# A change to a kernel

A Trainium2 kernel in raw Bass. Each change is traced through the code before it is run; then its result is given, and at the end why.

## The inputs

From the reference program:

~~~python
D_MODEL = 1024
BATCH = 1
SEQ = 1024
DEPTH = 1
GRID_W = 64
CTX_LEN = 256
H_A = 8
KV_A = 2
G_A = H_A // KV_A
DH_A = 64
WINDOW = 128
BLOCK = 128
BAND = BLOCK + 2 * WINDOW
H_B = 8
NOPE_B = 64
ROPE_B = 32
V_B = 64
Q_RANK = 384
KV_RANK = 256
MLA_SCALE = (NOPE_B + ROPE_B) ** -0.5
W_QA = H_A * DH_A
W_KA = KV_A * DH_A
W_VA = KV_A * DH_A
IN_WIDTHS = (W_QA, W_KA, W_VA, Q_RANK, KV_RANK, ROPE_B)
IN_DIM = sum(IN_WIDTHS)
SPLIT_POINTS = tuple(int(v) for v in np.cumsum(IN_WIDTHS)[:-1])
MIX_DIM = H_A * DH_A + H_B * V_B
N_EXPERTS = 16
CAP_FACTOR = 2
D_FF = 512
ROPE_BASE = 10000.0
EPS = 1e-6
CHUNK = 64
GDN_HEADS = 4
GDN_DK = 128
GDN_DV = 128
GDN_CONV = 4
ATT_HEADS = 8
ATT_DH = 64
ATT_BAND = 9
REL_CLIP = 128
D_FF_2 = 2816
FFN_CONV = 3
KEY_A = GDN_HEADS * GDN_DK
VAL_A = GDN_HEADS * GDN_DV
WIDTH_B = ATT_HEADS * ATT_DH
IN_SIZES = (KEY_A, KEY_A, VAL_A, VAL_A, GDN_HEADS, GDN_HEADS,
            WIDTH_B, WIDTH_B, WIDTH_B, D_MODEL, D_MODEL)
D_IN = sum(IN_SIZES)
def setup_inputs(seed=0):
    out = dict(first_inputs(seed))
    for name, value in second_inputs(seed + 1).items():
        if name != "x":
            out[name + "_2"] = value
    return out
def setup_inputs(seed=0):
    import zlib
    import numpy as np
    out = dict(_drawn_inputs(seed))
    spreads = {}
    factors = {'ctx': 2.696,
     'b_mod': 6.66,
     'norm_attn': 8.0,
     'norm_ffn': 6.896,
     'sink': 8.0,
     'q_norm': 8.0,
     'kv_norm': 8.0,
     'w_q_up': 2.856,
     'norm_mix_w_2': 4.714,
     'gdn_norm_w_2': 7.558,
     'norm_ffn_w_2': 13.36,
     'conv_ffn_b_2': 14.256,
     'norm_final_w_2': 7.48,
     'rel_bias_2': 3.419}
    for name, (base, spread) in spreads.items():
        noise = np.random.default_rng([zlib.crc32(name.encode()), seed]).standard_normal(out[name].shape)
        drawn = base * np.exp(spread * noise) if base else spread * noise
        out[name] = __import__('jax').numpy.asarray(drawn.astype(out[name].dtype))
    for name, factor in factors.items():
        out[name] = (out[name] * factor).astype(out[name].dtype)
    return out
~~~

## The kernel

This version passes the check below. Parts that the changes do not touch are left out, as marked.

~~~python
import numpy as np
import concourse.bass as bass
from concourse import mybir
F32 = mybir.dt.float32
BF16 = mybir.dt.bfloat16
U32 = mybir.dt.uint32
I32 = mybir.dt.int32
ALU = mybir.AluOpType
ACT = mybir.ActivationFunctionType
AX = mybir.AxisListType
P = 128
D = 1024
KD = D // P
SEQ, CTX = 1024, 256
NT, NC = SEQ // P, CTX // P
NK = NT + NC
BANK = 512
EPS = 1e-6
NEG = -1e30
HA, GA_, DA = 8, 4, 64
HB, NOPE, ROPE, VB_ = 8, 64, 32, 64
QKB = NOPE + ROPE
QR, KVR = 384, 256
# ... lines 24 to 26 left out
NE, CAP, FF = 16, 128, 512
KF = FF // P
GH, GDK = 4, 128
CHUNK = 64
HS, DS = 8, 64
LEAD = 512
# ... lines 33 to 36 left out
        self.eng, self.sem, self.n = eng, sem, 0
    def put(self, ins):
        ins.then_inc(self.sem, 1)
        self.n += 1
# ... lines 41 to 48 left out
        self.ps = nc.alloc_psum_tensor("banks", [P, 8 * BANK], F32)
# ... lines 50 to 52 left out
    def sem(self, name):
        self.mine.append(self.nc.alloc_semaphore(name))
        return self.mine[-1]
    def kept_sem(self, name):
        return self.nc.alloc_semaphore(name)
# ... lines 58 to 61 left out
    def area(self, name, at, *shape, dtype=F32, parts=P):
        n = int(np.prod(shape)) * (2 if dtype == BF16 else 4) // 4
        assert at + n <= self.words, (name, at, n, self.words)
        return self.nc.alloc_sbuf_tensor_at(name, [parts, *shape], dtype, offset=self.base + 4 * at)
    def bank(self, b, n=BANK):
        return self.ps[:, BANK * b:BANK * b + n]
# ... lines 68 to 82 left out
        def _(act):
            for i in range(0, len(groups), 2):
                pieces, target, scale, shift = groups[i]
                act.wait_ge(tp, i + 1)
                src = c.ps[0:target.shape[0], BANK * (i % 8):BANK * (i % 8) + P * len(pieces)]
                nc.scalar.activation(target, src, ACT.Identity, scale=1.0 if scale is None else scale,
                                     bias=0.0 if shift is None else shift).then_inc(by_act, 1)
# ... lines 90 to 104 left out
        last = nc.tensor.matmul(out[32 * (q % 4):32 * (q % 4) + 32, :], silu[:, q, :], w[:, q, :], start=q < 4, stop=q >= 4, skip_group_check=True)
# ... lines 106 to 109 left out
    cleared, silu, sums, copied, columns, link, scales = (c.sem(f"mod_{s}") for s in ("cleared", "silu", "sums", "copied", "columns", "link", "scales"))
    squared, rooted, inverted, normed, turned, by_act, by_dve = (
        c.sem(f"rows_{s}") for s in ("squared", "rooted", "inverted", "normed", "turned", "by_act", "by_dve"))
# ... lines 113 to 195 left out
    mm, vec, copied, sq, scaled, sd, rs, link, turn = (c.sem(f"in_{s}") for s in
                                                       ("product", "rotated", "copied", "squares", "scaled", "root", "recip", "banks", "link"))
    squared, rooted, inverted, normed, turned, by_act, by_dve = (
        c.sem(f"late_rows_{s}") for s in ("squared", "rooted", "inverted", "normed", "turned", "by_act", "by_dve"))
# ... lines 200 to 210 left out
    def factors(i):
        t0, n, q = groups[i]
        return (k.scale_a if t0 < NT else k.scale_ac)[:, q:q + 1], k.mod[:, q, t0 // NT:t0 // NT + 1]
# ... lines 214 to 318 left out
            def turned_out(slot):
                i = 2 * slot + 1
                dve.wait_ge(turned, i + 1)
                scale, shift = factors(i)
                nc.vector.tensor_scalar(target(i), bank_of(i), scale, shift, ALU.mult, ALU.add).then_inc(by_dve, 1)
# ... lines 324 to 363 left out
            def turned_out(slot):
                i = 2 * slot
                act.wait_ge(turned, i + 1)
                scale, shift = factors(i)
                nc.scalar.activation(target(i), bank_of(i), ACT.Identity, scale=scale, bias=shift).then_inc(by_act, 1)
# ... lines 369 to 403 left out
    mm, act_done, vec, kr, link = (c.sem(f"up{which}_{s}") for s in ("product", "copied", "rotated", "shared", "link"))
# ... lines 405 to 458 left out
            def _(pool):
                src = k.kr_key[:, :, :].unsqueeze(2).to_broadcast([P, NK, HB, ROPE])
                for t in range(n):
                    nc.gpsimd.tensor_copy(k.b_tok[:, t, :, NOPE:QKB], src[:, t]).then_inc(kr, 1)
                pool.wait_ge(kr, n)
# ... lines 464 to 466 left out
        self.masks, self.sink, self.bias = masks, sink, bias
        self.tiles = len(values[0])
def attend_pairs(c, k, name, pairs, bufs, bias_in=None, before=None):
    nc = c.nc
    scored, apart, negmax, exped, sunk, inverted, evened, turned, out_act, out_dve, mixed, taken, link = (
        c.sem(f"{name}_{s}") for s in ("scored", "apart", "negmax", "exped", "sunk", "inverted", "evened", "turned", "out_act", "out_dve",
                                       "mixed", "taken", "link"))
# ... lines 474 to 488 left out
        at = SET * BANK * (u % 2) + e * second(u) + a
        return c.ps[:, at:at + m]
    def both(u):
        at = SET * BANK * (u % 2)
# ... lines 493 to 506 left out
        at = BANK * (TURN + use_of_piece[g] % 2)
# ... lines 508 to 511 left out
    with nc.Block(no_gpsimd_drain=True) as block:
# ... lines 513 to 577 left out
        def _(dve):
# ... lines 579 to 586 left out
            for s in range(-2, n + 1):
                u = s + 2
                if u < n:
# ... lines 590 to 597 left out
                    else:
# ... lines 599 to 603 left out
                        for e in range(2):
                            step.put(nc.vector.tensor_tensor_reduce(out=pre[:, u % 2, e, 0:m], in0=scores(u, e, 0, m), in1=pair.bias[e],
                                                                    scale=1.0, scalar=NEG, op0=ALU.add, op1=ALU.max,
                                                                    accum_out=st[:, 0, e:e + 1]))
# ... lines 608 to 620 left out
        def _(pool):
            for s, pair in enumerate(pairs):
                m = P * pair.tiles
                pool.wait_ge(inverted, s + 1)
                for e in range(2):
                    nc.gpsimd.tensor_tensor(prob[:, s % 3, e, 0:m], prob[:, s % 3, e, 0:m], col[:, s % 4, 0, e:e + 1].to_broadcast([P, m]),
                                            ALU.mult).then_inc(evened, 1)
        @block.scalar
        def _(act):
            for s in range(-2, n):
# ... lines 631 to 633 left out
                if u < n:
                    pair, st = pairs[u], col[:, u % 4]
                    act.wait_ge(negmax, u + 1)
                    if pair.sink is not None:
                        nc.scalar.activation(st[:, 4, :], st[:, 3, :], ACT.Exp).then_inc(sunk, 1)
                    if u >= 3:
                        act.wait_ge(turned, of_pair[u - 3][-1] + 1)
                    m = P * pair.tiles
# ... lines 642 to 648 stand in the diff
    prob, probT, col = bufs
    n, W, HALF = 2 * len(heads), NK * P, NK // 2
# ... lines 651 to 654 left out
        at = W * (u % 2)
# ... lines 656 to 662 left out
        at = BANK * (TURN + (3 * u + i) % 2)
        return c.ps[:, at:at + P * PART[i][1]]
    def turned_out(eng, u, i):
        if i == 1:
            eng.wait_ge(out_dve, u + 1)
        else:
            eng.wait_ge(out_act, 2 * u + (1 if i == 0 else 2))
    def place(u, i):
# ... lines 671 to 678 stand in the diff
                g = 3 * u + i
                if g >= 2:
                    turned_out(pe, (g - 2) // 3, (g - 2) % 3)
# ... lines 682 to 686 left out
            def mix(p, half):
# ... lines 688 to 694 left out
                for j in range(HALF * half, HALF * half + HALF):
                    for e in range(2):
                        last = nc.tensor.matmul(out[64 * e:64 * e + 64, :], heads[p].values[e][j],
                                                probT[:, p % 2, e, P * j:P * j + P], start=j == 0, stop=j == NK - 1,
                                                skip_group_check=True)
                if half == 1:
                    last.then_inc(mixed, 1)
# ... lines 702 to 749 left out
        def _(act):
            for s in range(-2, n):
# ... lines 752 to 757 left out
                if u < n:
# ... lines 759 to 762 left out
                    nc.scalar.activation(prob[:, u % 3, :], scores(u), ACT.Exp, bias=st[:, 0, u % 2:u % 2 + 1],
                                         accum_out=st[:, 1, u % 2:u % 2 + 1]).then_inc(exped, 1)
# ... lines 765 to 767 left out
def first_attention(c, k, d, upto=99):
    nc = c.nc
    g = lambda t: list(range(t, t + 4))
    F = k.F
# ... lines 772 to 775 left out
    k.junk = k.tmp
    k.w_in_in = [c.sem(f"w_in_in{i}") for i in range(3)]
    k.w_out_in = [c.kept_sem(f"w_out_in{i}") for i in range(2)]
    k.late_in = c.sem("late_constants_in")
    k.tile_in = [c.kept_sem(f"tile_in{t}") for t in range(NK)]
# ... lines 781 to 810 left out
    k.OT = c.area("OT", F + 38832, KD, SEQ)
    bufs = (c.area("prob", F + 30464, 3, 2, 5 * P), c.area("probT", F + 34304, 2, 10 * P), c.area("softmax_columns", F + 36864, 4, 5, 2), None)
# ... lines 813 to 816 left out
    for j in range(4):
        for qt in range(NT):
# ... lines 819 to 834 left out
            pairs.append(Pair([k.qT_a[64 * e:64 * e + 64, j, P * qt:P * qt + P] for e in range(2)], keys,
                              [[k.v_a[:, t, 64 * e:64 * e + 64] for t in tiles] for e in range(2)],
                              k.OT[:, j, P * qt:P * qt + P], masks,
# ... lines 838 to 844 stand in the diff
    transpose_groups(c, "turn_qb", groups, k.ident)
    k.v_b = c.area("v_b", F + 14400, NK, 512)
    project_up(c, k, d, "kv")
    k.kT_b = c.area("kT_b", F + 19520, HB, NK * P, parts=QKB)
    groups = [([k.b_tok[:, t, h, :] for t in ts], k.kT_b[:, h, P * ts[0]:P * ts[0] + P * len(ts)], None, None)
              for ts in ([0, 1, 2, 3], [4, 5, 6, 7], [8, 9]) for h in range(HB)]
    transpose_groups(c, "turn_kb", groups, k.ident)
    bufs = (c.area("prob_b", F + 5440, 3, NK * P), c.area("probT_b", F + 9280, 2, 2, NK * P), c.area("softmax_columns_b", F, 4, 3, 2))
# ... lines 853 to 867 stand in the diff
    x1, xn, h2T, junk, stat = k.x1, k.xn, k.h2T, k.junk, k.stat
    aff, affT, vals, idxs, idxf, rev, cols, sel = k.route
    wg, wu, wd = k.expert_w
# ... lines 871 to 876 stand in the diff
        @block.sync
# ... lines 878 to 897 stand in the diff
            sp.dma_start(wd[1][:, :, :], d["w_down"][1]).then_inc(k.wd_in[1], 16)
            sp.wait_ge(slab_summed, 2)
            sp.wait_ge(y_out, 16 * NT)
            sp.dma_start(wg[2][:, :, :], d["w_gate"][2]).then_inc(k.wg_in[2], 16)
            sp.dma_start(wu[2][:, :, :], d["w_up"][2]).then_inc(k.wg_in[2], 16)
# ... lines 903 to 916 stand in the diff
                if t:
                    pe.wait_ge(h_by_act, t)
                    pe.wait_ge(h_by_dve, t)
                for q in range(KD):
                    last = nc.tensor.transpose(c.ps[:, 4 * BANK + P * q:4 * BANK + P * q + P], xn[:, t % 4, P * q:P * q + P], k.ident[:, :])
                last.then_inc(turned, 1)
            def rate(t):
                pe.wait_ge(h_by_act, t + 1)
                pe.wait_ge(h_by_dve, t + 1)
# ... lines 926 to 929 left out
                for q in range(KD):
                    last = nc.tensor.matmul(rated_rows(t)[32 * (q % 4):32 * (q % 4) + 32, :], k.w_router[:, q, :], h2T[:, t % 2, q, :],
                                            start=q < 4, stop=q >= 4, skip_group_check=True)
                last.then_inc(rated, 1)
            def pick(t):
# ... lines 935 to 954 stand in the diff
            last.then_inc(lists, 1)
# ... lines 956 to 962 stand in the diff
                nc.tensor.matmul(c.bank(2 + i), k.ident[:, :], k.gate_f[:, BANK * i:BANK * i + BANK], start=True, stop=False)
                nc.tensor.matmul(c.bank(2 + i), k.pick_all[:, :], k.gate_part[i][:, :], start=False, stop=True).then_inc(gate_made, 1)
            pe.wait_ge(ranked, 1)
            for i, (at, src) in enumerate(((0, vals), (0, idxf), (32, rev[0]), (32, rev[1]))):
# ... lines 967 to 969 left out
        def _(act):
            def turned_out(t):
                act.wait_ge(turned, t + 1)
                if t >= 2:
                    act.wait_ge(rated, t - 1)
                for q in range(4):
                    last = nc.scalar.activation(h2T[:, t % 2, q, :], c.ps[:, 4 * BANK + P * q:4 * BANK + P * q + P], ACT.Identity,
                                                scale=k.scale_f[:, q:q + 1], bias=k.mod[:, 16 + q, 0:1])
                last.then_inc(h_by_act, 1)
            def exponents(b):
                act.wait_ge(shifted, b + 1)
                a = aff[:, :, 32 * b:32 * b + NE]
                nc.scalar.activation(a, a, ACT.Exp).then_inc(exped, 1)
            def routed_out(t):
                act.wait_ge(rated, t + 1)
# ... lines 985 to 1006 stand in the diff
                act.wait_ge(slab_summed, i + 1)
                nc.scalar.activation(k.gate_part[i][:, :], c.bank(i), ACT.Identity).then_inc(slab_out, 1)
            for i in range(2):
                act.wait_ge(gate_made, i + 1)
                nc.scalar.activation(k.gate_f[:, BANK * i:BANK * i + BANK], c.bank(2 + i), ACT.Identity).then_inc(gate_out, 1)
# ... lines 1012 to 1029 stand in the diff
                    dve.wait_ge(rated, t - 1)
                for q in range(4, 8):
                    last = nc.vector.tensor_scalar(h2T[:, t % 2, q, :], c.ps[:, 4 * BANK + P * q:4 * BANK + P * q + P], k.scale_f[:, q:q + 1],
                                                   k.mod[:, 16 + q, 0:1], ALU.mult, ALU.add)
                last.then_inc(h_by_dve, 1)
            def normed_tile(t):
                dve.wait_ge(rooted, t + 1)
                nc.vector.reciprocal(stat[:, 2, t:t + 1], stat[:, 1, t:t + 1]).then_inc(inverted, 1)
                dve.wait_ge(inverted, t + 1)
# ... lines 1039 to 1041 left out
                nc.vector.tensor_scalar(xn[:, t % 4, :], x1[:, t, :], stat[:, 2, t:t + 1], None, ALU.mult).then_inc(normed, 1)
            def soften(b, part):
                a, s = aff[:, :, 32 * b:32 * b + NE], cols[:, :, 4 * b:4 * b + 4]
                wide = lambda x: x.unsqueeze(2).to_broadcast([P, 4, NE])
                if part == 0:
                    dve.wait_ge(logits, 4 * b + 4)
# ... lines 1048 to 1052 left out
                else:
                    dve.wait_ge(exped, b + 1)
                    step(nc.vector.reduce_sum(s[:, 1, :], a, AX.X))
# ... lines 1056 to 1084 stand in the diff
            step(nc.vector.tensor_copy(idxf[0:NE, :], idxs[0:NE, :]))
            dve.sem_inc(ranked, 1)
            dve.wait_ge(listed, 4)
# ... lines 1088 to 1095 left out
def experts(c, k, d):
# ... lines 1097 to 1101 left out
    wg, wu, wd = k.expert_w
    with nc.Block(no_gpsimd_drain=True) as block:
        @block.sync
        def _(sp):
            sp.dma_start(k.norm_rows[:, :], d["norm_final"]).then_inc(k.norm_rows_in, 16)
            for e in range(3, NE):
                sp.wait_ge(s["hidden"], e - 2)
                sp.dma_start(wg[e % 3][:, :, :], d["w_gate"][e]).then_inc(k.wg_in[e % 3], 16)
# ... lines 1110 to 1221 left out
                nc.vector.tensor_tensor(h[:, :], c.bank(3), act_out[:, :], ALU.mult).then_inc(s["gated"], 1)
# ... lines 1223 to 1227 left out
def join_blocks(c, k, d, loads, x, xw, junk, stat, hT, w_z, w_ba, ring, ring_in, ba_rows, z, w_v, T, T3):
    nc = c.nc
    squared, weighed, weighed_sq, rooted, inverted, scaled, passed, rooted2, inverted2, normed, turned, by_act, by_dve = (
        c.sem(f"join_{s}") for s in ("squared", "weighed", "weighed_squared", "rooted", "inverted", "scaled", "passed", "rooted2", "inverted2",
                                     "normed", "turned", "by_act", "by_dve"))
    x_out, mix_in = [c.sem(f"x2_out{i}") for i in range(NT)], c.sem("norm_mix_in")
    rows_summed, ba_made, ba_out, ba_picked = c.sem("z_rows_summed"), c.sem("ba_made"), c.sem("ba_out"), c.sem("ba_picked")
    product, copied, gated, stored = (c.sem(f"z_{s}") for s in ("product", "copied", "weighed", "stored"))
    B11, B12, B21, B22 = (hT[:, 4 * a:4 * a + 4, BANK * b:BANK * b + BANK] for a in range(2) for b in range(2))
    with nc.Block(no_gpsimd_drain=True) as block:
# ... lines 1238 to 1262 left out
            def roots(t):
                act.wait_ge(squared, t + 1)
                nc.scalar.activation(stat[:, 1, t:t + 1], stat[:, 0, t:t + 1], ACT.Sqrt, bias=k.eps[:, 0:1]).then_inc(rooted, 1)
# ... lines 1266 to 1268 left out
            def turned_out(t):
                act.wait_ge(turned, t + 1)
                for q in range(4):
                    last = nc.scalar.activation(hT[:, q, P * t:P * t + P], turned_at(t, q), ACT.Identity, scale=k.norm_mix[:, q:q + 1])
                last.then_inc(by_act, 1)
# ... lines 1274 to 1319 left out
            def turned_out(t):
                dve.wait_ge(turned, t + 1)
                if t == 0:
                    dve.wait_ge(mix_in, 16)
                for q in range(4, KD):
                    last = nc.vector.tensor_scalar(hT[:, q, P * t:P * t + P], turned_at(t, q), k.norm_mix[:, q:q + 1], None, ALU.mult)
                last.then_inc(by_dve, 1)
# ... lines 1327 to 1354 left out
        def _(pe):
            def turn(t):
# ... lines 1357 to 1396 left out
def first_experts(c, k, d):
    nc, F = c.nc, k.F
    k.x1 = c.area("x1", F + 9216, NT, D)
    k.xn = c.area("xn", F + 17408, 4, D)
    k.h2T = c.area("h2T", F + 21504, 2, KD, P)
    at = F + 23552
    k.route = (c.area("aff", at, 4, 32 + NE), c.area("affT", at + 192, BANK, parts=32 + NE), c.area("top_vals", at + 704, CAP, parts=32 + NE),
               c.area("top_idx", at + 832, CAP, dtype=U32, parts=32 + NE), c.area("top_idx_f", at + 960, CAP, parts=32 + NE),
               [c.area(f"turned_back{i}", at + 1088 + 128 * i, CAP, parts=32 + NE) for i in range(2)], c.area("route_cols", at + 1344, 3, NT),
               c.area("pairs", at + 1368, 6, NE))
    k.w_router, k.rated, k.pick16 = c.area("w_router", at + 1464, KD, 32), c.area("rated_rows", at + 1720, 2, P), c.area("pick16", at + 1976, NE)
# ... lines 1408 to 1413 stand in the diff
    k.y_dram = nc.dram_tensor("expert_sums", (SEQ, D), F32).ap()
    k.norm_rows_in = c.kept_sem("norm_rows_in")
    k.wg_in, k.wd_in = [c.sem(f"wg_in{i}") for i in range(3)], [c.sem(f"wd_in{i}") for i in range(3)]
# ... lines 1417 to 1425 left out
    k.w_z, k.w_z_in = c.area("w_z", F + 5680, KD, 512), c.kept_sem("w_z_in")
# ... lines 1427 to 1434 left out
class Filler:
# ... lines 1436 to 1438 left out
        self.product, self.copied = c.sem("side_product"), c.sem("side_copied")
# ... lines 1440 to 1443 left out
        at = max(self.points.values(), default=0)
# ... lines 1445 to 1447 left out
    def multiply(self, pe, key):
        nc = self.c.nc
        while self.n < self.points[key]:
            f, half, q = self.n // 16, self.n // 8 % 2, self.n % 8
# ... lines 1452 to 1462 left out
    def copy_out(self, act, key):
        nc = self.c.nc
        while 8 * (self.out + 1) <= self.points[key]:
            u = self.out
            f, half = u // 2, u % 2
# ... lines 1468 to 1483 left out
def delta_features(c, k, d, hT, w, w_in, qv, kT, v_tile, acc, u, sq, T, T3, S, part, rows, w_v):
    nc = c.nc
    rows_out, picked = c.sem("feat_rows_out"), c.sem("feat_picked")
    made, w_summed, first_out, corner_out, combined, tapped, conv, ready, squared, summed = (
        c.sem(f"feat_{s}") for s in ("product", "w_summed", "first_out", "corner_out", "combined", "tapped", "convolved", "ready", "squared",
                                     "summed"))
    K, N, H = 4, 6, BANK
    B11, B21, B22 = (hT[:, 4 * a:4 * a + 4, H * b:H * b + H] for a, b in ((0, 0), (1, 0), (1, 1)))
    T1, T2, T4 = (T[:, i, :, :] for i in range(3))
    BANK_OF = {1: 0, 6: 1, 7: 2, 2: 0, 5: 3, 3: 4, 4: 5}
    FREED = (None, 1, 2, 4, 5, 6)
    ORDER = (1, 6, 7, 2, 5, 3, 4)
# ... lines 1496 to 1503 left out
        flat, at = qv[:, :, :, :, :].rearrange("p h t r n -> p (h t r n)"), 2 * P * (NT * h + t0) - CHUNK
        last = 2 * P * (NT * h + NT - 1) + CHUNK
# ... lines 1506 to 1512 left out
    def factors(f, m):
        return {1: (block_of(f, 0, 0), B11), 2: (block_of(f, 0, 1), B21), 3: (sum_of(f, 2), B22), 4: (block_of(f, 1, 1), T4),
                5: (sum_of(f, 0), T1), 6: (sum_of(f, 1), T2), 7: (block_of(f, 1, 0), T3[:, :, :])}[m]
# ... lines 1516 to 1518 left out
        at = (2 * f + g) * K + K - 1 - j
# ... lines 1520 to 1522 left out
        def _(sp):
            for f in range(2, N):
                sp.wait_ge(made, 7 * (f - 1))
                sp.dma_start(w[f % 2][:, :, :], d["w_feat"][f]).then_inc(w_in[f % 2], 16)
# ... lines 1527 to 1650 left out
def delta_tokens(c, k, d, hT, w_v, v, qv, kT, v_tile, kd, kbg, vb, rows, fill):
    nc = c.nc
    rows_link = c.sem("first_rows_link")
    linear, exped, logged, gated, sums, exponents, scaled = (c.sem(f"gates_{s}") for s in ("linear", "exp", "log", "gate", "sums", "exponents",
                                                                                          "scaled"))
    copied, turned, used, stored, link = (c.sem(f"tokens_{s}") for s in ("copied", "turned", "used", "stored", "link"))
    product = k.v_made
    G = k.gates
    T = NT * GH
# ... lines 1660 to 1665 left out
        def _(sp):
            for f in range(2):
                fill.load_weights(sp, f)
            for t in range(NT):
                sp.wait_ge(copied, t + 1)
                sp.dma_start(k.v_dram[t], v[:, t, :]).then_inc(stored, 16)
            sp.wait_ge(stored, 16 * NT)
# ... lines 1673 to 1700 left out
        def _(pool):
            step = Chain(pool, rows_link)
            pool.wait_ge(exponents, 1)
            decay_rows(nc, k, step, *rows, 0)
            decay_rows(nc, k, step, *rows, 1)
# ... lines 1706 to 1772 left out
    spread, made, exps, exps_q, paired, at, placed, masked, one, base, t1, t1_out, z, sub, fin, uv_out, wt_out, link = (
        c.sem(f"inv_{s}") for s in ("spread", "made", "decay", "decay_q", "paired", "rows", "placed", "masked", "first", "base", "t1", "t1_out",
                                    "z", "sub", "final", "uv_out", "wt_out", "link"))
# ... lines 1776 to 1778 left out
    def bank(t, b, n=W):
        return c.bank(3 * (t % 2) + b, n)
# ... lines 1781 to 1796 left out
        def _(sp):
            for r in range(2):
                sp.dma_start(k.gates[C * r:C * r + C, G_IN, :], k.gates[C - C * r:2 * C - C * r, G_Q, :]).then_inc(gates_turned, 16)
            for f in range(5):
                fill.load_weights(sp, f + 2)
                fill.store(sp, f)
# ... lines 1803 to 1941 left out
def delta_scan(c, k, qv, kd, PT, UV, S, Sg, Us, o, tq, z, fill, gates_turned):
    nc = c.nc
    wq, us, ku, st, sg, ot, link = (c.sem(f"scan_{s}") for s in ("wq", "u", "ku", "state", "decayed", "out", "link"))
    N = SEQ // CHUNK
# ... lines 1946 to 1948 left out
        def _(sp):
            for t in range(NT):
                for r in range(2):
                    sp.dma_start(z[CHUNK * r:CHUNK * r + CHUNK, t], k.z_dram[t, CHUNK - CHUNK * r:2 * CHUNK - CHUNK * r]).then_inc(k.z_in, 16)
            fill.load_weights(sp, 7)
            fill.store(sp, 5)
# ... lines 1955 to 1975 left out
        def _(act):
            fill.copy_out(act, ("scan", N - 1))
# ... lines 1978 to 2005 left out
def gated_norm(c, k, o, z, tmp, cols, oaT, loads, fill):
    nc = c.nc
    sums, rooted, link, made, turned, out = (c.sem(f"gnorm_{s}") for s in ("sums", "root", "link", "made", "turned", "out"))
    T = NT * GH
# ... lines 2010 to 2012 left out
        def _(sp):
            for i in range(2):
                sp.wait_ge(fill.stored[i], 16 * 3)
            for f in range(6):
                sp.dma_start(fill.qkT[:, f, :], k.qk_dram[f]).then_inc(fill.loaded, 16)
            for dst, src, s in loads:
                sp.dma_start(dst, src).then_inc(s, 16)
# ... lines 2020 to 2057 left out
def mix_branches(c, k, d, hT, aT, bT, big, small, S, T, Ta, Tb, part, pr, sig, w_o, x, slot, xn, norm_row, stat, junk, hT3, ffn_w, WT, copies):
    nc = c.nc
    G, N = 8, 16
    s_in = [c.sem(f"branch_s_in{i}") for i in range(2)]
    made, rows_summed, w_summed, first_out, corner_out, combined, opened, scaled, mixed = (
        c.sem(f"branch_{s}") for s in ("product", "rows_summed", "w_summed", "first_out", "corner_out", "combined", "opened", "scaled", "mixed"))
    w_o_in, row_in = [c.sem(f"w_out_2_in{i}") for i in range(2)], c.sem("norm_row_in")
    w_o_summed, t_summed, made_o, copied_o, added = (c.sem(f"out_{s}") for s in ("w_summed", "t_summed", "product", "copied", "added"))
    squared, rooted, inverted, normed, turned, by_act, by_dve, stored = (
        c.sem(f"x3_{s}") for s in ("squared", "rooted", "inverted", "normed", "turned", "by_act", "by_dve", "stored"))
    H = BANK
    BANK_OF = {1: 0, 6: 1, 7: 2, 2: 0, 5: 3, 3: 4, 4: 5}
    FREED = (None, 1, 2, 4, 5, 6)
    ORDER = (1, 6, 7, 2, 5, 3, 4)
# ... lines 2072 to 2077 left out
    def row_sums(g):
        return [(T if g < G else Ta if g < 12 else Tb)[:, i, :, :] for i in range(3)]
# ... lines 2080 to 2095 left out
    def factors(g, m):
        B11, B12, B21, B22 = blocks(g)
        T1, T2, T4 = row_sums(g)
        return {1: (block_of(g, 0, 0), B11), 2: (block_of(g, 0, 1), B21), 3: (sum_of(g, 2), B22), 4: (block_of(g, 1, 1), T4),
                5: (sum_of(g, 0), T1), 6: (sum_of(g, 1), T2), 7: (block_of(g, 1, 0), B12)}[m]
    def ready(g, m):
        return 7 * g + ORDER.index(m) + 1
    PAIRS, USED = NT // 2, 10
# ... lines 2104 to 2263 left out
            def turned_out(n):
                t = TILES[n]
                act.wait_ge(turned, n + 1)
                nc.scalar.activation(hT3[:, 0:4, P * t:P * t + P], c.bank(4).rearrange("p (q n) -> p q n", q=4), ACT.Identity).then_inc(by_act, 1)
# ... lines 2268 to 2320 left out
            def add(g, f):
                at = 2 * (g - 12) + f
                dve.wait_ge(scaled, 2 * (g - G) + f + 1)
                nc.vector.tensor_tensor(sig[:, at, :], sig[:, at, :], sig[:, 8 + at, :], ALU.add).then_inc(mixed, 1)
# ... lines 2325 to 2335 left out
            def turned_out(n):
                t = TILES[n]
                dve.wait_ge(turned, n + 1)
                nc.vector.tensor_copy(hT3[:, 4:8, P * t:P * t + P], c.bank(5).rearrange("p (q n) -> p q n", q=4)).then_inc(by_dve, 1)
# ... lines 2340 to 2421 left out
def ffn_up(c, k, d, hT, raw, L1, L2, X2, act, acc, u, corners, T, part, chain, down):
    nc = c.nc
    NP, H, Q, ENDING, SUMMED, RING = NF2 // 2, BANK, BANK // 2, 4, 6, 8
# ... lines 2425 to 2445 left out
    def added(p, m, n):
        return COMBINED * p + ADDED_AT[m] + n
# ... lines 2448 to 2937 left out
    def put(name, *shape, dtype=F32):
        n = int(np.prod(shape)) * (2 if dtype == BF16 else 4) // 4
        t = c.area("s_" + name, at[0], *shape, dtype=dtype)
        at[0] += -(-n // 8) * 8
        return t
# ... lines 2943 to 3009 left out
        def _(pe):
            pe.wait_ge(fill.loaded, 16 * 6)
            pe.wait_ge(h_in[0], 16 * NT)
# ... lines 3013 to 3113 left out
    def put(name, *shape, dtype=F32, parts=P):
        n = int(np.prod(shape)) * (2 if dtype == BF16 else 4) // 4
        t = c.area(name, at[0], *shape, dtype=dtype, parts=parts)
        at[0] += -(-n // 8) * 8
        return t
# ... lines 3119 to 3226 left out
~~~

## The check

Each version is built for the chip and then run in the instruction-level simulator with its race detector on. The run must end, and the outputs must be finite and agree with the reference within bounds. A version can fail by a data race, a semaphore race, a deadlock, NaN or inf, wrong values, a read of memory that it has not written, or a refusal by the build. The simulator fills memory that was never written with NaN and refuses most reads of bytes that still belong to an earlier tile.

## Change 1, to the kernel above

~~~diff
--- before.py
+++ after.py
@@ -642,7 +642,7 @@
                     for e in range(2):
                         nc.scalar.activation(prob[:, u % 3, e, 0:m], scores(u, e, 0, m) if pre is None else pre[:, u % 2, e, 0:m],
                                              ACT.Exp, bias=st[:, 1, e:e + 1], accum_out=st[:, 2, e:e + 1]).then_inc(exped, 1)
-def attend_latent(c, k, name, heads, bufs, before=None):
+def attend_latent(c, k, name, heads, bufs, d):
     nc = c.nc
     scored, negmax, exped, evened, turned, out_act, out_dve, mixed, taken, link = (
         c.sem(f"{name}_{s}") for s in ("scored", "negmax", "exped", "evened", "turned", "out_act", "out_dve", "mixed", "taken", "link"))
@@ -671,8 +671,19 @@
         a, m = PART[i]
         return probT[:, (u // 2) % 2, u % 2, P * a:P * (a + m)]
     with nc.Block(no_gpsimd_drain=True) as block:
-        if before is not None:
-            block.sync(before)
+        @block.sync
+        def _(sp):
+            sp.dma_start(k.w_out[0], d["w_out"][0]).then_inc(k.w_out_in[0], 16)
+            sp.wait_ge(mixed, n // 4)
+            sp.dma_start(k.w_out[1], d["w_out"][1]).then_inc(k.w_out_in[1], 16)
+        @block.gpsimd
+        def _(pool):
+            for half in range(2):
+                pool.wait_ge(k.w_out_in[half], 16)
+                row = k.gate_a[:, BANK * half:BANK * half + BANK].unsqueeze(1).to_broadcast([P, 2, BANK])
+                for q in range(0, KD, 2):
+                    w = k.w_out[half][:, q:q + 2, :]
+                    nc.gpsimd.tensor_tensor(w, w, row, ALU.mult).then_inc(k.w_out_gated, 1)
         @block.tensor
         def _(pe):
             def turn(u, i):
@@ -838,7 +849,8 @@
                               k.sink[:, :].rearrange("p (e j) -> p j e", e=2)[:, j, :]))
     attend_pairs(c, k, "window", pairs, bufs, before=up_weights)
     k.b_tok = c.area("b_tok", F + 6720, NK, HB, QKB)
-    k.qT_b = c.area("qT_b", F + 30464, HB, SEQ, parts=QKB)
+    qT_and_w = c.area("qT_b_and_w_out", F + 30464, HB, SEQ)
+    k.qT_b = qT_and_w[0:QKB, :, :]
     project_up(c, k, d, "q")
     groups = [([k.b_tok[:, t, h, :] for t in g(t0)], k.qT_b[:, h, P * t0:P * t0 + BANK], QKB ** -0.5, None)
               for t0 in (0, 4) for h in range(HB)]
@@ -853,15 +865,15 @@
     heads = [Pair([k.qT_b[:, 2 * i + e, P * qt:P * qt + P] for e in range(2)], [k.kT_b[:, 2 * i + e, :] for e in range(2)],
                   [[k.v_b[:, t, 64 * (2 * i + e):64 * (2 * i + e) + 64] for t in range(NK)] for e in range(2)],
                   k.OT[:, 4 + i, P * qt:P * qt + P]) for i in range(HB // 2) for qt in range(NT)]
-    k.w_out = [c.area("w_out0", F + 1024, KD, BANK), c.area("w_out1", F + 5120, KD, BANK)]
-    def out_weights(sp):
-        sp.dma_start(k.w_out[0][:, :, :], d["w_out"][0]).then_inc(k.w_out_in[0], 16)
-    attend_latent(c, k, "latent", heads, bufs, before=out_weights)
+    k.w_out = [c.area("w_out0", F + 1024, KD, BANK)[:, :, :],
+               qT_and_w[:, 0:HB // 2, :].rearrange("p h n -> p (h n)").rearrange("p (q n) -> p q n", n=BANK)]
+    k.w_out_gated = c.kept_sem("w_out_gated")
+    attend_latent(c, k, "latent", heads, bufs, d)
 def mix_and_route(c, k, d):
     nc = c.nc
-    product, gated, summed, squared, rooted, inverted, normed, turned, h_by_act, h_by_dve, logits = (
-        c.sem(f"mix_{s}") for s in ("product", "gated", "summed", "squared", "rooted", "inverted", "normed", "turned", "h_by_act", "h_by_dve",
-                                    "logits"))
+    product, first_out, combined, w_summed, rows_summed, squared, rooted, inverted, normed, turned, h_by_act, h_by_dve, logits = (
+        c.sem(f"mix_{s}") for s in ("product", "first_out", "combined", "w_summed", "rows_summed", "squared", "rooted", "inverted", "normed",
+                                    "turned", "h_by_act", "h_by_dve", "logits"))
     shifted, exped, soft, lists, ranked, listed, link = (
         c.sem(f"route_{s}") for s in ("shifted", "exped", "soft", "lists", "ranked", "listed", "link"))
     xn_out, y_out, router_in = [c.sem(f"xn_out{i}") for i in range(4)], c.sem("x1_out"), c.sem("router_in")
@@ -871,6 +883,24 @@
     rated, rows_out = c.sem("route_rated"), c.sem("route_rows_out")
     slab_in, slab_summed, slab_out, gate_made, gate_out = (c.sem(f"gate_f_{s}") for s in ("slab_in", "summed", "copied", "made", "out"))
     NR = CAP // 8
+    NPAIR, ORDER, COMBINED = NT // 2, (1, 2, 6, 5, 3, 7, 4), 10
+    BANK_OF = {1: 0, 2: 0, 6: 1, 5: 2, 3: 3, 7: 1, 4: 3}
+    B11, B12, B21, B22 = (k.w_out[half][:, 4 * low:4 * low + 4, :] for low in range(2) for half in range(2))
+    T1, T2, T4 = k.mix_T12[:, 0], k.mix_T12[:, 1], k.mix_T4[:, :, :]
+    def rows_of(t, low):
+        return k.OT[:, 4 * low:4 * low + 4, P * t:P * t + P]
+    def row_sums(p, i):
+        return k.mix_S[:, p % 2, i]
+    def factors(p, m):
+        a, b = 2 * p, 2 * p + 1
+        return {1: (rows_of(a, 0), B11), 2: (rows_of(a, 1), B21), 3: (row_sums(p, 2), B22), 4: (rows_of(b, 1), T4),
+                5: (row_sums(p, 0), T1), 6: (row_sums(p, 1), T2), 7: (rows_of(b, 0), B12)}[m]
+    def made(p, m):
+        return 7 * p + ORDER.index(m) + 1
+    def added(p, n):
+        return COMBINED * p + n
+    def complete(t):
+        return added(t // 2, 5 if t % 2 == 0 else 10)
     def rated_rows(t):
         return c.bank(7 - t // 4)[:, BANK // 2 + P * (t % 2):BANK // 2 + P * (t % 2) + P]
     with nc.Block(no_gpsimd_drain=True) as block:
@@ -878,20 +908,23 @@
         def _(sp):
             for t in range(NT):
                 sp.dma_start(x1[:, t, :], d["x"][0, P * t:P * t + P, :]).then_inc(k.tile_in[t], 16)
-            sp.dma_start(k.w_out[1][:, :, :], d["w_out"][1]).then_inc(k.w_out_in[1], 16)
             sp.dma_start(k.w_router[:, :, :], d["w_router"]).then_inc(router_in, 16)
             sp.dma_start(k.pick16[:, :], d["pick16"]).then_inc(router_in, 16)
-            sp.dma_start(wg[0][:, :, :], d["w_gate"][0]).then_inc(k.wg_in[0], 16)
-            sp.dma_start(wu[0][:, :, :], d["w_up"][0]).then_inc(k.wg_in[0], 16)
-            sp.dma_start(wd[0][:, :, :], d["w_down"][0]).then_inc(k.wd_in[0], 16)
-            sp.wait_ge(product, NT)
-            sp.dma_start(k.gate_slab[0][:, :, :], d["w_mod"][10]).then_inc(slab_in, 16)
-            for t in range(NT):
+            def rows_out_of(t):
                 sp.wait_ge(normed, t + 1)
                 sp.dma_start(k.xn_dram[P * t:P * t + P, :], xn[:, t % 4, :]).then_inc(xn_out[t % 4], 16)
                 sp.dma_start(k.y_dram[P * t:P * t + P, :], x1[:, t, :]).then_inc(y_out, 16)
-            sp.wait_ge(product, 2 * NT)
-            sp.dma_start(k.gate_slab[1][:, :, :], d["w_mod"][11]).then_inc(slab_in, 16)
+            for t in range(NT - 2):
+                rows_out_of(t)
+            sp.wait_ge(product, 7 * NPAIR)
+            for i in range(2):
+                sp.dma_start(k.gate_slab[i][:, :, :], d["w_mod"][10 + i]).then_inc(slab_in, 16)
+            sp.wait_ge(combined, COMBINED * NPAIR)
+            sp.dma_start(wg[0][:, :, :], d["w_gate"][0]).then_inc(k.wg_in[0], 16)
+            for t in range(NT - 2, NT):
+                rows_out_of(t)
+            sp.dma_start(wu[0][:, :, :], d["w_up"][0]).then_inc(k.wg_in[0], 16)
+            sp.dma_start(wd[0][:, :, :], d["w_down"][0]).then_inc(k.wd_in[0], 16)
             sp.dma_start(wg[1][:, :, :], d["w_gate"][1]).then_inc(k.wg_in[1], 16)
             sp.dma_start(wu[1][:, :, :], d["w_up"][1]).then_inc(k.wg_in[1], 16)
             sp.wait_ge(slab_summed, 1)
@@ -903,14 +936,37 @@
             sp.dma_start(wd[2][:, :, :], d["w_down"][2]).then_inc(k.wd_in[2], 16)
             for i in range(4):
                 sp.wait_ge(xn_out[i], 16 * (NT // 4))
+        @block.gpsimd
+        def _(pool):
+            pool.wait_ge(k.w_out_gated, KD)
+            for p in range(NPAIR):
+                n, a, b = 4 * p, 2 * p, 2 * p + 1
+                if p >= 2:
+                    pool.wait_ge(product, 7 * (p - 1))
+                nc.gpsimd.tensor_tensor(row_sums(p, 0), rows_of(b, 0), rows_of(b, 1), ALU.add).then_inc(rows_summed, 1)
+                pool.wait_ge(rows_summed, n + 1)
+                nc.gpsimd.tensor_tensor(row_sums(p, 1), row_sums(p, 0), rows_of(a, 0), ALU.subtract).then_inc(rows_summed, 1)
+                nc.gpsimd.tensor_tensor(rows_of(b, 0), rows_of(a, 0), rows_of(b, 0), ALU.subtract).then_inc(rows_summed, 1)
+                pool.wait_ge(rows_summed, n + 2)
+                nc.gpsimd.tensor_tensor(row_sums(p, 2), rows_of(a, 1), row_sums(p, 1), ALU.subtract).then_inc(rows_summed, 1)
+            pool.wait_ge(rows_summed, 4 * NPAIR)
         @block.tensor
         def _(pe):
-            def mix(half, t):
-                i = NT * half + t
-                if i >= 4:
-                    pe.wait_ge(gated, i - 3)
-                for q in range(KD):
-                    last = nc.tensor.matmul(c.bank(i % 4), k.OT[:, q, P * t:P * t + P], k.w_out[half][:, q, :], start=q == 0, stop=q == KD - 1)
+            def mix(p, m):
+                if m == 2:
+                    pe.wait_ge(first_out, p + 1)
+                elif m in (7, 4):
+                    pe.wait_ge(combined, added(p, {7: 2, 4: 5}[m]))
+                elif p:
+                    pe.wait_ge(combined, added(p - 1, {1: 1, 6: 6, 5: 8, 3: 10}[m]))
+                if m in (5, 6, 7, 3):
+                    pe.wait_ge(rows_summed, 4 * p + {5: 1, 6: 2, 7: 3, 3: 4}[m])
+                if m in (5, 6, 7, 4):
+                    pe.wait_ge(w_summed, {5: 1, 6: 2, 7: 3, 4: 4}[m])
+                x, w = factors(p, m)
+                for q in range(4):
+                    last = nc.tensor.matmul(c.bank(BANK_OF[m]), x[:, q, :], w[:, q, :], start=q == 0 and m != 2, stop=q == 3,
+                                            skip_group_check=True)
                 last.then_inc(product, 1)
             def turn(t):
                 pe.wait_ge(normed, t + 1)
@@ -935,20 +991,35 @@
                 pe.wait_ge(rows_out, t + 1)
                 nc.tensor.matmul(c.bank(6 + t // 4)[:, NE * (t % 4):NE * (t % 4) + NE], k.rated[:, t % 2, :], k.pick16[:, :], start=True, stop=True,
                                  skip_group_check=True).then_inc(logits, 1)
-            pe.wait_ge(k.w_out_in[0], 16)
-            for t in range(NT):
-                mix(0, t)
-            pe.wait_ge(k.w_out_in[1], 16)
-            pe.wait_ge(router_in, 32)
-            for t in range(NT + 3):
-                if t < NT:
-                    mix(1, t)
-                if 0 <= t - 3 < NT:
-                    pick(t - 3)
-                if 0 <= t - 1 < NT:
-                    turn(t - 1)
-                if 0 <= t - 2 < NT:
-                    rate(t - 2)
+            pe.wait_ge(k.w_out_gated, KD)
+            for p in range(NPAIR):
+                mix(p, 1)
+                if p:
+                    turn(2 * p - 2)
+                mix(p, 2)
+                mix(p, 6)
+                if p:
+                    turn(2 * p - 1)
+                mix(p, 5)
+                if p == 1:
+                    pe.wait_ge(router_in, 32)
+                if p:
+                    rate(2 * p - 2)
+                mix(p, 3)
+                if p:
+                    rate(2 * p - 1)
+                mix(p, 7)
+                if p:
+                    pick(2 * p - 2)
+                mix(p, 4)
+                if p:
+                    pick(2 * p - 1)
+            turn(NT - 2)
+            turn(NT - 1)
+            rate(NT - 2)
+            pick(NT - 2)
+            rate(NT - 1)
+            pick(NT - 1)
             pe.wait_ge(soft, 2)
             for j in range(4):
                 last = nc.tensor.transpose(c.ps[0:32 + NE, 6 * BANK + P * j:6 * BANK + P * j + P], aff[:, j, :], k.ident[:, :])
@@ -956,7 +1027,7 @@
             for i in range(2):
                 pe.wait_ge(slab_in, 16 * (i + 1))
                 if i == 0:
-                    pe.wait_ge(summed, 2 * NT)
+                    pe.wait_ge(combined, COMBINED * NPAIR)
                 mod_sums(nc, c.bank(i), k.silu_c, k.gate_slab[i]).then_inc(slab_summed, 1)
             for i in range(2):
                 pe.wait_ge(slab_out, i + 1)
@@ -985,22 +1056,29 @@
                 if t >= 2:
                     act.wait_ge(logits, t - 1)
                 nc.scalar.activation(k.rated[:, t % 2, :], rated_rows(t), ACT.Identity).then_inc(rows_out, 1)
-            for t in range(NT + 1):
+            def roots(t):
+                act.wait_ge(combined, complete(t))
                 if t:
-                    turned_out(t - 1)
-                if t >= 2:
-                    routed_out(t - 2)
-                if t < NT:
-                    act.wait_ge(summed, NT + t + 1)
-                    if t:
-                        act.wait_ge(squared, t)
-                    nc.scalar.activation(junk[:, :], x1[:, t, :], ACT.Square, scale=D ** -0.5, accum_out=stat[:, 0, t:t + 1]).then_inc(squared, 1)
-                    act.wait_ge(squared, t + 1)
-                    nc.scalar.activation(stat[:, 1, t:t + 1], stat[:, 0, t:t + 1], ACT.Sqrt, bias=k.eps[:, 0:1]).then_inc(rooted, 1)
-                if t == 6:
-                    exponents(0)
-                if t == 7:
-                    nc.scalar.activation(cols[:, 2, 0:1], k.eps[:, 0:1], ACT.Exp)
+                    act.wait_ge(squared, t)
+                nc.scalar.activation(junk[:, :], x1[:, t, :], ACT.Square, scale=D ** -0.5, accum_out=stat[:, 0, t:t + 1]).then_inc(squared, 1)
+                act.wait_ge(squared, t + 1)
+                nc.scalar.activation(stat[:, 1, t:t + 1], stat[:, 0, t:t + 1], ACT.Sqrt, bias=k.eps[:, 0:1]).then_inc(rooted, 1)
+            for p in range(NPAIR):
+                act.wait_ge(product, made(p, 1))
+                if p >= 2:
+                    act.wait_ge(combined, added(p - 2, 9))
+                nc.scalar.activation(k.mix_part[:, p % 2, :], c.bank(0), ACT.Identity).then_inc(first_out, 1)
+                if p:
+                    turned_out(2 * p - 2)
+                    turned_out(2 * p - 1)
+                    routed_out(2 * p - 2)
+                    routed_out(2 * p - 1)
+                roots(2 * p)
+                roots(2 * p + 1)
+            turned_out(NT - 2)
+            exponents(0)
+            turned_out(NT - 1)
+            routed_out(NT - 2)
             routed_out(NT - 1)
             exponents(1)
             for i in range(2):
@@ -1012,18 +1090,9 @@
         @block.vector
         def _(dve):
             step = Chain(dve, link)
-            def mixed(half, t):
-                i = NT * half + t
-                at = slice(BANK * half, BANK * half + BANK)
-                tmp = k.tmp[:, BANK * (i % 2):BANK * (i % 2) + BANK]
-                if half == 0:
-                    dve.wait_ge(k.tile_in[t], 16 * 2)
-                dve.wait_ge(product, i + 1)
-                if i >= 2:
-                    dve.wait_ge(summed, i - 1)
-                nc.vector.tensor_tensor(tmp, c.bank(i % 4), k.gate_a[:, at], ALU.mult).then_inc(gated, 1)
-                dve.wait_ge(gated, i + 1)
-                nc.vector.tensor_tensor(x1[:, t, at], tmp, x1[:, t, at], ALU.add).then_inc(summed, 1)
+            def add(out, x, y, op, after):
+                dve.wait_ge(combined, after)
+                nc.vector.tensor_tensor(out, x, y, op).then_inc(combined, 1)
             def turned_out(t):
                 dve.wait_ge(turned, t + 1)
                 if t >= 2:
@@ -1056,29 +1125,56 @@
                     step(nc.vector.reciprocal(s[:, 1, :], s[:, 1, :]))
                     nc.vector.tensor_tensor(a, a, wide(s[:, 1, :]), ALU.mult).then_inc(soft, 1)
             step(nc.vector.memset(aff[:, :, :], 0.0))
-            for t in range(NT):
-                mixed(0, t)
-            for t in range(NT + 1):
-                if t < NT:
-                    mixed(1, t)
-                if t:
-                    turned_out(t - 1)
-                if t < NT:
-                    normed_tile(t)
-                if t == 6:
+            dve.wait_ge(k.w_out_gated, KD)
+            nc.vector.tensor_tensor(T1, B12, B11, ALU.subtract).then_inc(w_summed, 1)
+            dve.wait_ge(w_summed, 1)
+            nc.vector.tensor_tensor(T2, B22, T1, ALU.subtract).then_inc(w_summed, 1)
+            nc.vector.tensor_tensor(B12, B22, B12, ALU.subtract).then_inc(w_summed, 1)
+            dve.wait_ge(w_summed, 2)
+            nc.vector.tensor_tensor(T4, T2, B21, ALU.subtract).then_inc(w_summed, 1)
+            low, high = slice(0, BANK), slice(BANK, D)
+            for p in range(NPAIR):
+                a, b, part = x1[:, 2 * p, :], x1[:, 2 * p + 1, :], k.mix_part[:, p % 2, :]
+                if p:
+                    turned_out(2 * p - 2)
+                dve.wait_ge(k.tile_in[2 * p], 16 * 2)
+                dve.wait_ge(product, made(p, 2))
+                nc.vector.tensor_tensor(a[:, low], a[:, low], c.bank(0), ALU.add).then_inc(combined, 1)
+                dve.wait_ge(first_out, p + 1)
+                dve.wait_ge(product, made(p, 6))
+                nc.vector.tensor_tensor(part, part, c.bank(1), ALU.add).then_inc(combined, 1)
+                if p:
+                    turned_out(2 * p - 1)
+                add(a[:, high], a[:, high], part, ALU.add, added(p, 2))
+                dve.wait_ge(product, made(p, 5))
+                add(a[:, high], a[:, high], c.bank(2), ALU.add, added(p, 3))
+                if p == NPAIR - 1:
                     soften(0, 0)
-                if t == 7:
-                    soften(0, 1)
+                dve.wait_ge(product, made(p, 3))
+                add(a[:, high], a[:, high], c.bank(3), ALU.add, added(p, 4))
+                normed_tile(2 * p)
+                dve.wait_ge(product, made(p, 7))
+                add(part, part, c.bank(1), ALU.add, added(p, 3))
+                dve.wait_ge(k.tile_in[2 * p + 1], 16 * 2)
+                add(b[:, high], b[:, high], part, ALU.add, added(p, 6))
+                add(b[:, high], b[:, high], c.bank(2), ALU.add, added(p, 7))
+                add(b[:, low], b[:, low], part, ALU.add, added(p, 6))
+                dve.wait_ge(product, made(p, 4))
+                add(b[:, low], b[:, low], c.bank(3), ALU.subtract, added(p, 9))
+                if p == NPAIR - 1:
+                    turned_out(NT - 2)
+                normed_tile(2 * p + 1)
+            turned_out(NT - 1)
+            soften(0, 1)
             soften(1, 0)
             soften(1, 1)
             dve.wait_ge(lists, 1)
-            step(nc.vector.tensor_copy(affT[:, :], c.bank(6)[0:32 + NE, :]))
             for r in range(NR):
-                top = vals[:, 8 * r:8 * r + 8]
-                step(nc.vector.max(top, affT[:, :]))
-                step.put(nc.vector.max_index(idxs[:, 8 * r:8 * r + 8], top, affT[:, :]))
+                top, left = vals[:, 8 * r:8 * r + 8], affT[:, :] if r else c.bank(6)[0:32 + NE, :]
+                step(nc.vector.max(top, left))
+                step.put(nc.vector.max_index(idxs[:, 8 * r:8 * r + 8], top, left))
                 if r < NR - 1:
-                    step(nc.vector.match_replace(affT[:, :], top, affT[:, :], -1.0))
+                    step(nc.vector.match_replace(affT[:, :], top, left, -1.0))
             step.wait()
             step.put(nc.vector.tensor_copy(rev[0][32:32 + NE, :], vals[32:32 + NE, ::-1]))
             step.put(nc.vector.tensor_copy(rev[1][32:32 + NE, :], idxs[32:32 + NE, ::-1]))
@@ -1408,6 +1504,8 @@
     k.junk = c.area("route_junk", k.rope_at, D)
     k.gate_slab, k.gate_part = [c.area(f"gate_slab{i}", F + a, KD, BANK) for i, a in enumerate((1024, 5120))], [c.area("gate_part0", k.silu_rows_at + 392, BANK),
                                                                                                          c.area("gate_part1", k.rope_at + D, BANK)]
+    k.mix_T12, k.mix_T4 = c.area("w_out_sums", F + 5120, 2, 4, BANK), c.area("w_out_sums4", F + 25600, 4, BANK)
+    k.mix_S, k.mix_part = c.area("OT_sums", F + 34560, 2, 3, 4, P), c.area("mix_part", F + 27648, 2, BANK)
     k.valT = c.area("valT", F + 37888, NE)
     k.idxT = c.area("idxT", F + 37904, NE, dtype=U32)
     k.xn_dram = nc.dram_tensor("xn_rows", (SEQ, D), F32).ap()
~~~

### Trace

1. Hunks in order.
- `attend_latent`: `before` gives way to a sync body loading `w_out[0]` and, after `mixed >= n//4`, `w_out[1]`; a Pool body scales both by `gate_a`, incrementing `w_out_gated`.
- `first_attention`: `qT_b` becomes partitions 0 to 95 of a 128-partition area; `w_out[1]` moves onto its heads 0 to 3.
- `mix_and_route` names: new semaphores, a seven-product scheme, banks 0 to 3.
- sync: `w_out[1]` load gone, slab and expert loads moved.
- Pool: row sums into `mix_S`, and in place into `OT`.
- PE, ACT, DVE: loops now run per pair; the first top-8 round reads bank 6 directly.
- `first_experts`: `mix_T12`, `mix_T4`, `mix_S`, `mix_part`.

2. Does the `w_out[1]` load overwrite live queries? `heads` has 4*8 = 32 pairs, so n = 64 and n//4 = 16. Pairs 0 to 15 have i = 0, 1, so they read heads 0 to 3. `mixed` rises once per pair, after its second half; a pair's scores feed its mix, so at 16 those heads are no longer read. Bytes: F+30464 to F+34560 is 4096 words = 8*512. Later pairs use heads 4 to 7, from F+34560. This closes.

3. Gating count: per half q = 0, 2, 4, 6, so 4+4 = 8 = KD. PE and Pool in the next block each begin with `wait_ge(k.w_out_gated, KD)`, DVE has it before its first read of the weights, and the semaphore is kept. Pool waits for the full 16 of each load. Operands are SBUF, shape [P,2,512], legal on Pool. `gate_a` was already alive for the later mix. Whether lines 702 to 749 also hold a Pool body is not printed; the latent list has no `inverted` semaphore such as the window's Pool body waits on, so nothing printed points to one.

4. Algebra, with A11, A12 the halves of a and A21, A22 those of b. S1=A21+A22, S2=S1-A11, S3=A11-A21 (in A21's place), S4=A12-S2; T1=B12-B11, T2=B22-T1, T3=B22-B12 (in B12's place), T4=T2-B21. DVE forms a.low += P1+P2, a.high += P1+P6+P5+P3, b.high += P1+P6+P7+P5, b.low += P1+P6+P7-P4. These are Winograd's identities, and B11..B22 unpack low-major with half inner, as needed. The gate multiplies output columns, so scaling weights beforehand is equivalent. Values agree.

5. In-place writes. Pool waits `rows_summed >= n+1` before S2 and S3, so S1 has finished reading A21. S4 waits n+2: can S3's increment meet it instead of S2's? Each Q7 core works in order and completion needs all eight, so S2 completes first. DVE is likewise FIFO for `w_summed >= 2`. PE reads S3 and T3 only for m=7, after counts 4p+3 and 3. `mix_S` reuse at p=2 waits `product >= 7`, all of pair 0; p=3 waits 14.

6. Banks. DVE increments per pair: 1 a.low, 2 part+P6, 3, 4, 5 a.high, 6 part+P7, 7, 8 b.high, 9, 10 b.low. Bank 0: P1, copied under `first_out`, then P2 with start False adds on set bits; next P1 waits `added(p-1,1)`. Bank 1: P7 waits 2, next P6 waits 6. Bank 2: P5 waits the prior 8. Bank 3: P4 waits 5, next P3 waits the prior 10. `mix_part` slot p%2 is rewritten after `added(p-2,9)`, its last reader. Each `add` waits for the operand it needs (2,3,4,3,6,7,6,9). No overlap on banks 0 to 3.

7. Loop by hand. p=0: PE m=1, ACT copies, m=2, 6, 5, 3, 7, 4; ACT `roots(0)` at combined 5, `roots(1)` at 10; DVE `normed_tile(0)` after its fifth add. p=1: PE m=1 waits combined 1, `turn(0)` waits normed 1, m=2 waits `first_out` 2, m=6, `turn(1)`. DVE does `turned_out(0)` first and `turned_out(1)` after count 12, whose P6 precedes `turn(1)` on PE. `rate(0)`, m=3, `rate(1)`, m=7, `pick(0)`, m=4, `pick(1)`; ACT's routed copies wait rated 1 and 2, both reached before the picks. p=2 has the same shape, with `turned_out(2)` waiting rated 1, reached at p=1. No cycle.

8. Last trip, bank 6. `rate(4)` writes bank 6 while `soften(0,0)` reads logits 0 to 3 there: ordered? The deciding waits would be in lines left out. The old order also needed `rate(4)` kept from that read. If `rate(4)` waits for the softmax shift, is there a cycle? DVE reaches `soften(0,0)` after product `made(3,5)`, issued before `rate(4)`, and before waiting `made(3,3)`. No cycle shows on the printed lines. Similarly `rate(2p-1)` no longer follows `pick(2p-2)`, which used to guarantee that ACT had left the shared bank; the wait in 926 to 929 is unseen. The rated columns are disjoint (t%2), so bytes do not clash; only a bank overlap stays open, with all of `mix(p,3)` between.

9. Tail: `turn(6)`, `turn(7)`, `rate(6)`, `pick(6)`, `rate(7)`, `pick(7)`. ACT: `turned_out(6)`, exponents, `turned_out(7)` (rated 6, already reached), `routed_out(6)`, `routed_out(7)`. DVE: `turned_out(6)`, `normed_tile(7)`, `turned_out(7)`, soften. `turn(7)` waits normed 8; `roots(7)` precedes ACT's `turned_out(6)`. Closes.

10. Areas. `mix_T12` F+5120 to 9216, ending at `x1`; `mix_T4` F+25600 to 27648, after the route data ending at F+25544; `mix_part` to F+28672; `w_out[1]` to F+34560; `mix_S` to F+37632, below `valT` at F+37888. Slabs over `w_out[0]` and `mix_T12` wait `product >= 28`, after every PE read and, through PE's waits, every DVE sum. `wg[0]` waits combined 40, after the last use of `mix_part`; `wu[0]` and `wd[0]` follow. Expert addresses are not printed.

11. `slab_in`: both slab loads are now issued back to back, and PE waits 16, then 32. The Trainium skill warns that two DMAs in flight on one semaphore can meet the lower count together. Does the change create this? Before, the second load waited for `product` and `normed`, never for `slab_in`, so the loads were never ordered by a semaphore. The change only narrows their spacing. The hazard stays open and depends on how the detector treats two loads from one queue.

12. sync: `rows_out_of(0..5)` need normed 6; then product 28 and combined 40, neither of which needs tile 6 or 7 stored. `xn` slots 2 and 3 were stored at t=2, 3. No deadlock.

13. Top-8: `max`, `max_index` and `match_replace` each take one PSUM tensor, legal on DVE; PE touches bank 6 only before `lists`, and its printed work after it is in banks 0 to 3 until `ranked`. `affT` is first written by round 0's `match_replace` and read from round 1.

14. Weighing: algebra, counts, aliases and loops close. Open are `slab_in` (a possible C) and the rated bank overlap (a possible B), neither certain. The riskiest new access is the load over `qT_b`, closed by `sp.wait_ge(mixed, n // 4)`. The forecast is a pass.

Verdict before the run: it passes the check (chance of passing: 70 in 100).

### Result

The version failed with a data race.

~~~text
PsumBankConflict: PSUM bank conflict (core 0): Activation READ(banks) and the earlier PE WRITE(banks) both use PSUM bank 7, partitions 0-31, and nothing orders them: the earlier instruction is PE instruction #3181 and engine Activation is only synchronized with PE instructions through #3172.
Prior Instruction I-7645 :  PE Matmult out=[dt.float32@banks_set+3968:[[4096, 32], [1, 128]]] in=[dt.float32@h2T_7416_set+1536:[[2048, 128], [1, 128]], dt.float32@w_router_7426_set+128:[[256, 128], [1, 32]]] start_tensor_calc=False stop_tensor_calc=True tile_size=(128, 32) tile_position=(0, 0) 
Current Instruction I-7958 : ACT Activation wait:S[route_rated]>=1 out=[dt.float32@rated_rows_7427_set:[[256, 128], [1, 128]]] in=[dt.float32@banks_set+3840:[[4096, 128], [1, 128]], 0, 1, 0] func=ActivationFunctionType.Identity  update:S[route_rows_out]++1
~~~

## Trying a fix

Step 8 left this bank overlap open. PE #3181 is `rate(1)` at 3968, q = 4; ACT reads `rated_rows(0)` at 3840, both in bank 7. `rate` must wait for the previous `rows_out`, which also covers `rate(3)`, `rate(5)` and `rate(7)`.

~~~diff
--- before.py
+++ after.py
@@ -978,4 +978,6 @@
                 last.then_inc(turned, 1)
             def rate(t):
+                if t:
+                    pe.wait_ge(rows_out, t)
                 pe.wait_ge(h_by_act, t + 1)
                 pe.wait_ge(h_by_dve, t + 1)
~~~

`rate(t)` now starts after ACT has copied row tile t-1 out, so no odd tile meets that read. No cycle appears: `routed_out(2p-2)` needs `turn(2p-1)` and `rate(2p-2)`, both earlier on PE, and older picks. Later `rows_out` increments need later `rated` counts, so they follow the wait. Left open are bank 6 between `soften(0, 0)` and `rate(4)`, resting on left-out lines, and the two slab loads on `slab_in`. A pass is likely. Chance of passing: 82 in 100.

The patched version failed with a semaphore race.

~~~text
SemaphoreRace: PE (I-7910) waits for semaphore $147 gate_f_slab_in >= 16, which can be met by SP (I-7481) (incremented it to 16) and also by SP (I-7482) (incremented it to 32): on hardware the wait may pass after either.
~~~

### A second try, on top of the first

The bank 7 conflict is gone; another fault that it hid now shows. PE waits for `gate_f_slab_in` at 16, and two SP loads, I-7481 and I-7482, raise it to 16 and to 32. Step 11 left this open. The change placed both `gate_slab` loads in one loop after `sp.wait_ge(product, 7 * NPAIR)`, with nothing between them. Each load counts 16, its packets may spread over engines that finish apart, and nothing orders the second load's increments after PE's first wait or after the first load's. Parts of both can then make the first 16, with slab 0 incomplete. The second load has to be issued after the first has counted 16. A wait on SP supplies that and leaves PE's counts of 16 and 32 as they are; a second semaphore would also do, at the price of one more allocation.

~~~diff
--- before.py
+++ after.py
@@ -919,4 +919,6 @@
             sp.wait_ge(product, 7 * NPAIR)
             for i in range(2):
+                if i:
+                    sp.wait_ge(slab_in, 16)
                 sp.dma_start(k.gate_slab[i][:, :, :], d["w_mod"][10 + i]).then_inc(slab_in, 16)
             sp.wait_ge(combined, COMBINED * NPAIR)
~~~

The second load's increments now come after all 16 of the first, so PE's wait for 16 has one source and its wait for 32 needs both. SP's new wait depends only on its own issued load, so no cycle arises; the stores of tiles 6 and 7 and the expert loads follow later. No area or semaphore is added. A further fault may still hide, in left-out waits on `wg_in` or in the values, but most of the schedule has been recounted. Chance of passing: 84 in 100.

The patched version passed the check.

The run confirms both repairs together; the patched version was not run on a chip. The fault is cured, with more order than needed: the wait on SP gives up the overlap of the two slab loads and holds back the stores and expert loads behind it. The wait in `rate` supplies a missing order for tiles 1 and 3; for tile 7 it adds none, since in the tail `pick(6)` already stood before `rate(7)`. That `rate(4)` is kept from the bank 6 read of `soften(0, 0)` rests on left-out lines and on the run that passed. No other printed place needs mending.

## Why change 1 failed

The PSUM page of the Trainium skill decides the first fault: two engines' accesses to one bank and 32-partition quadrant must be ordered, even at different columns. Before the change, `pick(t - 3)` ran ahead of `rate(t - 2)`, and `pick` holds `pe.wait_ge(rows_out, t + 1)`. On a chip, a TensorE write that meets a ScalarE read there raises `PSUM_COLLISION` and can corrupt the read.

The second rule: a wait for at least a count is safe against a further increment if that increment is ordered after the wait or after the increments that it counted; here neither held for the second load.

The trace in hindsight. Step 8 reached the place and let it go: "The rated columns are disjoint (t%2), so bytes do not clash; only a bank overlap stays open, with all of `mix(p,3)` between." Intervening PE work orders nothing against ACT, and the guard goes by bank and quadrant, not by address. The printed waits of `rate` are `h_by_act` and `h_by_dve`. ACT's `turned_out(2 * p - 1)` raises `h_by_act` just before ACT issues `routed_out(2 * p - 2)`, so the release of `rate(2 * p - 1)` comes before the read, not after it. The old order showed `pick` as the printed guard that was lost. Step 7 checked the same trips for cycles only, and step 14 turned the open B into a forecast of a pass.

Step 11 named the second fault too and left it open. Its sentences "so the loads were never ordered by a semaphore" and "The change only narrows their spacing" do not hold. The kernel before the change passed the same check with both loads on `slab_in`, so something ordered the second load's increments. Between the loads stood SP's waits for every `normed` count and for `product` at 2 * NT, and the change took all of them from between the loads. Which chain through these waits reached back to the first load is not printed; it is inferred from the earlier pass.

To carry over. When a software-pipelined PE loop is reordered, check for each matmul that an earlier PE wait covers the other engine's last access to the same PSUM bank and quadrant, even at other columns; a moved `pick` can carry the only such wait. When two loads that share a semaphore are moved together, check that the second's increments still come after the wait for the first, or after the increments which that wait counts.
